# A change to a kernel

A Trainium2 kernel in Tile. Each change is traced through the code before it is run; then its result is given, and at the end why.

## The inputs

From the reference program:

~~~python
D_MODEL = 2048
BATCH = 1
SEQ = 256
DEPTH = 2
DEC_BATCH = 1
DEC_SEQ = 64
PAST_LEN = 256
CHUNK = 64
N_EVEN = (DEPTH + 1) // 2
N_ODD = DEPTH // 2
EPS = 1e-6
SSM_HEAD_DIM = 64
SSM_INNER = D_MODEL
SSM_HEADS = SSM_INNER // SSM_HEAD_DIM
SSM_GROUPS = 4
SSM_STATE = 128
SSM_CONV = 4
SSM_CONV_DIM = SSM_INNER + 2 * SSM_GROUPS * SSM_STATE
ATT_HEAD_DIM = 64
ATT_INNER = D_MODEL
ATT_HEADS = ATT_INNER // ATT_HEAD_DIM
ATT_KV_HEADS = 8
ATT_GROUP = ATT_HEADS // ATT_KV_HEADS
KV_DIM = ATT_KV_HEADS * ATT_HEAD_DIM
WINDOW = 128
CONV_WIDTH = 2 * D_MODEL
SHORT_CONV = 3
EVEN_PROJ = 2 * SSM_INNER + 2 * SSM_GROUPS * SSM_STATE + SSM_HEADS + 2 * ATT_INNER + 2 * KV_DIM
EVEN_MIX = SSM_INNER + ATT_INNER
kernel_name = "hybrid_ssd_swa_shortconv_stream_step"
_drawn_inputs = setup_inputs
def setup_inputs(seed: int = 0) -> dict:
    key = jax.random.key(seed)
    ks = jax.random.split(key, 32)
    def nrm(k, shape, s=1.0):
        return s * jax.random.normal(k, shape, jnp.float32)
    D = D_MODEL
    dt0 = jnp.exp(jax.random.uniform(ks[13], (N_EVEN, SSM_HEADS), jnp.float32, math.log(1e-3), math.log(1e-1)))
    return {
        'x_prompt': nrm(ks[0], (BATCH, SEQ, D)),
        'x_sample': nrm(ks[1], (DEC_BATCH, DEC_SEQ, D)),
        'c_prompt': nrm(ks[2], (BATCH, D)),
        'c_sample': nrm(ks[3], (DEC_BATCH, D)),
        'cache_k': nrm(ks[4], (N_EVEN, DEC_BATCH, WINDOW, ATT_KV_HEADS, ATT_HEAD_DIM)),
        'cache_v': nrm(ks[5], (N_EVEN, DEC_BATCH, WINDOW, ATT_KV_HEADS, ATT_HEAD_DIM)),
        'state_conv_a': nrm(ks[6], (N_EVEN, DEC_BATCH, SSM_CONV - 1, SSM_CONV_DIM)),
        'state_ssm': nrm(ks[7], (N_EVEN, DEC_BATCH, SSM_HEADS, SSM_HEAD_DIM, SSM_STATE), 0.1),
        'state_conv_c': nrm(ks[8], (N_ODD, DEC_BATCH, SHORT_CONV - 1, CONV_WIDTH)),
        'w_ada': nrm(ks[9], (DEPTH, D, 3 * D), D ** -0.5),
        'b_ada': nrm(ks[10], (DEPTH, 3 * D), 0.01),
        'norm_pre': 1.0 + nrm(ks[11], (DEPTH, D), 0.1),
        'norm_post': 1.0 + nrm(ks[12], (DEPTH, D), 0.1),
        'w_in_even': nrm(ks[14], (N_EVEN, D, EVEN_PROJ), D ** -0.5),
        'conv_a_w': nrm(ks[15], (N_EVEN, SSM_CONV, SSM_CONV_DIM), SSM_CONV ** -0.5),
        'conv_a_b': nrm(ks[16], (N_EVEN, SSM_CONV_DIM), 0.1),
        'dt_bias': dt0 + jnp.log(-jnp.expm1(-dt0)),
        'a_log': jnp.log(jax.random.uniform(ks[17], (N_EVEN, SSM_HEADS), jnp.float32, 1.0, 16.0)),
        'd_skip': 1.0 + nrm(ks[18], (N_EVEN, SSM_HEADS), 0.1),
        'norm_ssm': 1.0 + nrm(ks[19], (N_EVEN, SSM_INNER), 0.1),
        'sinks': nrm(ks[20], (N_EVEN, ATT_HEADS)),
        'w_out_even': nrm(ks[21], (N_EVEN, EVEN_MIX, D), EVEN_MIX ** -0.5),
        'w_in_odd': nrm(ks[22], (N_ODD, D, 4 * CONV_WIDTH), D ** -0.5),
        'conv_c_w': nrm(ks[23], (N_ODD, SHORT_CONV, CONV_WIDTH), SHORT_CONV ** -0.5),
        'w_out_odd': nrm(ks[24], (N_ODD, CONV_WIDTH, D), CONV_WIDTH ** -0.5),
    }
def setup_inputs(seed=0):
    import zlib
    import numpy as np
    out = dict(_drawn_inputs(seed))
    spreads = {}
    factors = {'sinks': 8.0}
    for name, (base, spread) in spreads.items():
        noise = np.random.default_rng([zlib.crc32(name.encode()), seed]).standard_normal(out[name].shape)
        drawn = base * np.exp(spread * noise) if base else spread * noise
        out[name] = __import__('jax').numpy.asarray(drawn.astype(out[name].dtype))
    for name, factor in factors.items():
        out[name] = (out[name] * factor).astype(out[name].dtype)
    return out
~~~

## The kernel

This version passes the check below.

~~~python
from contextlib import ExitStack
import concourse.bass as bass
import concourse.tile as tile
from concourse import mybir
from concourse.masks import make_identity
from concourse._compat import with_exitstack
F32 = mybir.dt.float32
F32R = mybir.dt.float32r
I32 = mybir.dt.int32
AF = mybir.ActivationFunctionType
ALU = mybir.AluOpType
AX = mybir.AxisListType
PSUM = bass.MemoryType.PSUM
D = 2048
KT = D // 128
TP, TS = 256, 64
T = TP + TS
NH = 32
NEG = -1.0e30
EPS = 1e-6
LOOK = 2
SPE = 18
AHEAD = 3
RATE_A, RATE_B, RATE_C, RATE_D = 0.55, 0.2, 0.6, 0.14
SEGS = ((0, 0, TP), (1, TP, T))
@with_exitstack
def hybrid_stream_step(ctx: ExitStack, tc: tile.TileContext, i, o):
    nc = tc.nc
    V, S, G, PE = nc.vector, nc.scalar, nc.gpsimd, nc.tensor
    const = ctx.enter_context(tc.tile_pool(name="const", bufs=1))
    wp = ctx.enter_context(tc.tile_pool(name="wp", bufs=3))
    act = ctx.enter_context(tc.tile_pool(name="act", bufs=21))
    psm = ctx.enter_context(tc.tile_pool(name="psm", bufs=3, space=PSUM))
    pss = ctx.enter_context(tc.tile_pool(name="pss", bufs=4, space=PSUM))
    psa = ctx.enter_context(tc.tile_pool(name="psa", bufs=1, space=PSUM))
    dram = ctx.enter_context(tc.tile_pool(name="dram", bufs=1, space=bass.MemoryType.DRAM))
    wk = ctx.enter_context(tc.tile_pool(name="wk", bufs=2))
    ev = ExitStack()
    sp = [ev.enter_context(tc.tile_pool(name="spe", bufs=SPE)), 512]
    def gtile(name, dt=F32):
        return act.tile([128, 4, T], dt, tag="G", name=name)
    def stile(shape, name):
        t = sp[0].tile([128, sp[1]], F32, tag="S", name=name)
        n = 1
        for d in shape[1:]:
            n *= d
        t = t[:, 0:n]
        if len(shape) == 3:
            t = t.rearrange("p (a b) -> p a b", a=shape[1])
        return t[0 : shape[0]]
    def mmps(name):
        return psm.tile([128, T], F32, tag="mm", name=name)
    def sps(shape, name):
        return pss.tile(shape, F32, tag="sm", name=name)
    def load(name, ap, pool=None, eng=None):
        t = (pool or const).tile(list(ap.shape), F32, name=name)
        (eng or nc.sync).dma_start(t, ap)
        return t
    cT = load("cT", i["cT"])
    xin = [gtile(f"x{g}") for g in range(4)]
    for g in range(4):
        nc.sync.dma_start(xin[g], i["xT"][:, 4 * g : 4 * g + 4, :])
    w0 = [act.tile([128, 4, 256], F32, tag="G", name=f"w0_{n}") for n in range(8)]
    for n in range(4):
        nc.sync.dma_start(w0[n], i["wada0"][n])
    early = [wp.tile([128, 16, 128], F32, tag="w", name=f"early{n}") for n in range(2)]
    for n in range(2):
        nc.sync.dma_start(early[n][:, 0:8, :], i["ws1"][0][n])
    for n in range(4, 8):
        nc.sync.dma_start(w0[n], i["wada0"][n])
    bada = load("bada", i["badaT"], eng=G)
    gpre = load("gpre", i["gpreT"], eng=G)
    gpost = load("gpost", i["gpostT"], eng=G)
    V.tensor_scalar(bada[:, :, 1, :], bada[:, :, 1, :], 1.0, None, op0=ALU.add)
    ident = const.tile([128, 128], F32, name="ident")
    make_identity(nc, ident)
    ones = const.tile([128, 128], F32, name="ones")
    V.memset(ones, 1.0)
    tri = const.tile([128, 128], F32, name="tri")
    G.affine_select(tri, ones, pattern=[[1, 128]], base=0, channel_multiplier=-1, compare_op=ALU.is_ge, fill=0.0)
    cs = const.tile([128, KT, 32], F32, name="cs")
    V.memset(cs, 0.0)
    S.activation(cs[:, :, 0:2], cT, AF.Silu)
    es = const.tile([128, 2, 32], F32, name="es")
    V.memset(es, 0.0)
    for s in range(2):
        V.memset(es[:, s, s : s + 1], 1.0)
    jobs, tasks, wait = [], [], [0]
    side = {"gen": None, "rate": 0.0, "due": 0.0}
    def tick():
        if side["gen"]:
            side["due"] += side["rate"]
            while side["due"] >= 1.0:
                side["due"] -= 1.0
                if next(side["gen"], None) is None:
                    side["gen"] = None
                    break
        if tasks:
            wait[0] -= 1
            if wait[0] <= 0:
                step()
    def step():
        w = next(tasks[0], None)
        if w is None:
            tasks.pop(0)
            w = 1
        wait[0] = w
    def run():
        for _ in jobs.pop(0)():
            tick()
    def flush():
        while jobs:
            run()
    def finish_tasks():
        while tasks:
            step()
    def finish_side():
        while side["gen"] and next(side["gen"], None) is not None:
            pass
        side["gen"] = None
    def split(dst_h, dst_l, src):
        S.activation(dst_h, src, AF.Copy)
        V.tensor_tensor(dst_l, src, dst_h.bitcast(F32), op=ALU.subtract)
    def block(src, name, entries, h, pool=wp):
        if early:
            w = early.pop(0)
        else:
            w = pool.tile([128, 16 if pool is wp else 8, 128], F32, tag="w" if pool is wp else "G", name=name)
            nc.sync.dma_start(w[:, 0 : len(entries), :], src)
        for hf in range(len(entries) // 8):
            wh = wp.tile([128, 8, 128], F32R, tag="wh", name=f"{name}h{hf}")
            wl = wp.tile([128, 8, 128], F32R, tag="wl", name=f"{name}l{hf}")
            split(wh, wl, w[:, 8 * hf : 8 * hf + 8, :])
            def mm(wh=wh, wl=wl, part=entries[8 * hf : 8 * hf + 8]):
                for n, (get, kt, st, en, then) in enumerate(part):
                    ps = get()
                    xh, xl = h[0][kt // 4][:, kt % 4, :], h[1][kt // 4][:, kt % 4, :]
                    PE.matmul(ps, lhsT=wh[:, n, :], rhs=xh, start=st, stop=False)
                    PE.matmul(ps, lhsT=wh[:, n, :], rhs=xl, start=False, stop=False)
                    PE.matmul(ps, lhsT=wl[:, n, :], rhs=xh, start=False, stop=en)
                    if then:
                        then(ps)
                    if n % 4 == 3:
                        yield
            jobs.append(mm)
            while len(jobs) > LOOK:
                run()
    def once(name, make=mmps):
        got = []
        def get():
            if not got:
                got.append(make(name))
            return got[0]
        return get
    def unit(src, name, h, then):
        get = once("p" + name)
        block(src, "w" + name, [(get, k, k == 0, k == 15, then if k == 15 else None) for k in range(16)], h)
    def pair(src, name, h, k0, then):
        en = []
        for n in range(2):
            get = once(f"p{name}{n}")
            en += [(get, k0 + k, k == 0, k == 7, then[n] if k == 7 else None) for k in range(8)]
        block(src, "w" + name, en, h)
    mod = [const.tile([128, 3, KT, 2], F32, name=f"mod{l}") for l in range(2)]
    ada_ps = {}
    def ada_pe(l, b, sub, make=None, end=True, raw=None):
        if sub == 0:
            ada_ps[b] = make(f"adap{b}")[:, 0:128] if make else psa.tile([128, 128], F32, tag="ada", name=f"adap{l}_{b}")
        ps = ada_ps[b]
        w = raw
        if raw is None:
            w = wp.tile([128, 4, 512], F32, tag="w", name=f"adaw{l}_{b}_{sub}")
            nc.sync.dma_start(w, i["wada"][l, b, sub])
        for k in range(4):
            kt = 4 * sub + k
            for q in range(4):
                PE.matmul(ps[32 * q : 32 * q + 32, :], lhsT=cs[:, kt, :],
                          rhs=(w[k] if raw else w[:, k, :])[:, 128 * q : 128 * q + 128],
                          start=kt == 0, stop=kt == 15)
        if sub == 3 and end:
            ada_end(l, b, ps)
    def ada_side(blocks):
        kts = [(l, b, kt) for l, b in blocks for kt in range(16)]
        raw = {}
        def fetch(n):
            if n < len(kts):
                l, b, kt = kts[n]
                raw[n] = stile([128, 512], f"adas{l}_{b}_{kt}")
                nc.sync.dma_start(raw[n], i["wada"][l, b, kt // 4, :, kt % 4, :])
        for n in range(AHEAD):
            fetch(n)
        yield 1
        acc = None
        for n, (l, b, kt) in enumerate(kts):
            fetch(n + AHEAD)
            w = raw.pop(n)
            if kt == 0:
                acc = [stile([128, 512], f"adac{l}_{b}_{s}") for s in range(2)]
            for s in range(2):
                c = cs[:, kt, s : s + 1]
                if kt == 0:
                    V.tensor_scalar(acc[s], w, c, None, op0=ALU.mult)
                else:
                    V.scalar_tensor_tensor(acc[s], w, c, acc[s], op0=ALU.mult, op1=ALU.add)
            if kt == 15:
                ps = psa.tile([128, 128], F32, tag="ada", name=f"adap{l}_{b}")
                for s in range(2):
                    for q in range(4):
                        PE.matmul(ps[32 * q : 32 * q + 32, :], lhsT=es[:, s, :],
                                  rhs=acc[s][:, 128 * q : 128 * q + 128], start=s == 0, stop=s == 1)
                ada_end(l, b, ps)
            yield 1
    def ada_end(l, b, ps, one=None):
        row = wk.tile([128, 128], F32, tag="arow", name=f"adar{l}_{b}_{one}")
        nr = 128 if one is None else 64
        S.activation(row[0:nr], ps[0:nr], AF.Copy)
        pt = sps([128, 128], f"adat{l}_{b}_{one}")
        PE.transpose(pt[:, 0:nr], row[0:nr], ident[0:nr, 0:nr])
        got = pt.rearrange("p (q s) -> p q s", q=4)[:, :, 0:2]
        if one is not None:
            for m in range(2):
                V.tensor_scalar(mod[0][:, m, one, :], got[:, m, :], bada[:, 0, m, one : one + 1],
                                gpre[:, 0, one : one + 1] if m else 1.0, op0=ALU.add, op1=ALU.mult)
        elif b < 8:
            dst = mod[l][:, 0:2, 2 * b : 2 * b + 2, :]
            bia = bada[:, l, 0:2, 2 * b : 2 * b + 2]
            V.tensor_tensor(dst, got.rearrange("p (m t) s -> p m t s", m=2),
                            bia.unsqueeze(3).to_broadcast([128, 2, 2, 2]), op=ALU.add)
            V.tensor_tensor(dst[:, 1], dst[:, 1],
                            gpre[:, l, 2 * b : 2 * b + 2].unsqueeze(2).to_broadcast([128, 2, 2]),
                            op=ALU.mult)
        else:
            t0 = 4 * (b - 8)
            dst = mod[l][:, 2, t0 : t0 + 4, :]
            V.tensor_tensor(dst, got, bada[:, l, 2, t0 : t0 + 4].unsqueeze(2).to_broadcast([128, 4, 2]),
                            op=ALU.add)
            V.tensor_tensor(dst, dst, gpost[:, l, t0 : t0 + 4].unsqueeze(2).to_broadcast([128, 4, 2]),
                            op=ALU.mult)
    TB = ((0, 0, 128), (128, 0, 128), (192, 64, 64))
    def rstd(ps, n, name, table=False):
        v = wk.tile([128, 3], F32, tag="rv", name=name + "v")
        vh = wk.tile([128, 3], F32, tag="rh", name=name + "h")
        y = wk.tile([128, 3], F32, tag="ry", name=name + "y")
        t = wk.tile([128, 3], F32, tag="rt", name=name + "t")
        V.tensor_scalar(v, ps, 1.0 / n, EPS, op0=ALU.mult, op1=ALU.add)
        V.tensor_scalar(vh, ps, -0.5 / n, -0.5 * EPS, op0=ALU.mult, op1=ALU.add)
        if table:
            S.activation(t, v, AF.Sqrt)
            V.reciprocal(y, t)
        else:
            V.tensor_scalar(t.bitcast(I32), v.bitcast(I32), 1, None, op0=ALU.logical_shift_right)
            V.tensor_scalar(y.bitcast(I32), t.bitcast(I32), -1.0, float(0x5F3759DF), op0=ALU.mult, op1=ALU.add)
        for _ in range(1 if table else 3):
            V.tensor_tensor(t, y, y, op=ALU.mult)
            V.tensor_tensor(t, t, vh, op=ALU.mult)
            V.scalar_tensor_tensor(y, t, 1.5, y, op0=ALU.add, op1=ALU.mult)
        dg = wk.tile([128, 3, 128], F32, tag="dg", name=name + "d", bufs=1)
        pb = sps([128, T], name + "b")
        for b, (t0, c0, n_) in enumerate(TB):
            V.tensor_scalar(dg[:, b, :], ident, y[:, b : b + 1], None, op0=ALU.mult)
            PE.matmul(pb[:, t0 + c0 : t0 + c0 + n_], lhsT=ones, rhs=dg[:, b, c0 : c0 + n_], start=True, stop=True)
        return pb
    def by_token(acc, name, one):
        ps = sps([128, 3], name)
        for b, (t0, _, _) in enumerate(TB):
            PE.matmul(ps[:, b : b + 1], lhsT=acc[:, t0 : t0 + 128], rhs=one, start=True, stop=True)
        return ps
    def sumsq(acc, t, first, name):
        sq = stile([128, T], name)
        S.activation(sq, t, AF.Square)
        if first:
            V.tensor_copy(acc, sq)
        else:
            V.tensor_tensor(acc, acc, sq, op=ALU.add)
    def modulate(xt, rs, l, k0, nk, h):
        for kt in range(k0, k0 + nk):
            g, k = kt // 4, kt % 4
            if k == 0:
                h[0].append(gtile(f"hh{l}_{g}", F32R))
                h[1].append(gtile(f"hl{l}_{g}", F32R))
            t = stile([128, T], f"mt{l}_{kt}")
            for s, a, b in SEGS:
                sc, sh = mod[l][:, 1, kt, s : s + 1], mod[l][:, 0, kt, s : s + 1]
                hi = h[0][g][:, k, a:b]
                V.scalar_tensor_tensor(t[:, a:b], xt[g][:, k, a:b], sc, rs[:, a:b], op0=ALU.mult, op1=ALU.mult)
                S.activation(hi, t[:, a:b], AF.Identity, bias=sh)
                V.scalar_tensor_tensor(h[1][g][:, k, a:b], t[:, a:b], sh, hi.bitcast(F32),
                                       op0=ALU.add, op1=ALU.subtract)
    first = [(0, b, sub) for b in range(8) for sub in range(4)]
    sums = [stile([128, T], f"ss{n}") for n in range(2)]
    for k in range(KT):
        sumsq(sums[k % 2], xin[k // 4][:, k % 4, :], k < 2, f"ss0_{k}")
    acc0 = sums[0]
    V.tensor_tensor(acc0, acc0, sums[1], op=ALU.add)
    rsb = stile([128, T], "rsb")
    S.activation(rsb, rstd(by_token(acc0, "ss0t", ones[:, 0:1]), D, "r0"), AF.Copy)
    del first[0:4]
    del first[-4:]
    def ada_first(t):
        ps = psa.tile([128, 128], F32, tag="ada", name=f"adaf{t}")
        for kt in range(16):
            for q in range(2):
                PE.matmul(ps[32 * q : 32 * q + 32, :], lhsT=cs[:, kt, :],
                          rhs=w0[4 * t + kt // 4][:, kt % 4, 128 * q : 128 * q + 128], start=kt == 0, stop=kt == 15)
        ada_end(0, 0, ps, t)
    ada_first(0)
    ep = ev.enter_context(tc.tile_pool(name="ep", bufs=1))
    kT = [stile([128, 448], f"kT{p}") for p in range(4)]
    vt = [stile([128 if n < 3 else 64, 512], f"vt{n}") for n in range(4)]
    for p in range(4):
        G.dma_start(kT[p][:, 256:384], i["cachekT"][:, p, :])
    G.dma_start(vt[2], i["cachev"])
    sinks = load("sinks", i["sinksT"], ep, G)
    cw = load("cw", i["convaw"], ep, G)
    cb = load("cb", i["convab"], ep, G)
    dskip = load("dskip", i["dskipT"], ep, G)
    nssm = load("nssm", i["normssm"], ep, G)
    dtb = load("dtb", i["dtb"], ep, G)
    cprev = load("cprev", i["cprev"], ep, G)
    alog = ep.tile([128, NH], F32, name="alog")
    G.dma_start(alog, i["alog"].to_broadcast([128, NH]))
    nca = ep.tile([128, 24, 2, 3], F32, name="nca")
    h0 = ([], [])
    acc = [gtile(f"acc{g}") for g in range(2)]
    qps = {p: act.tile([128, 5, 4, 64], F32, tag="G", name=f"q{p}") for p in range(2)}
    gps = {p: gtile(f"g{p}") for p in range(2)}
    PIECES = ((0, 1), (1, 1), (2, 2), (4, 4), (8, 4), (12, 4))
    def start_unit(n, ps, j):
        g, u = n // 4, n % 4
        if g < 2:
            a = dst = acc[g][:, u, :]
        elif g % 2 == 0:
            a = dst = qps[g // 2 - 1][:, :, u, :]
            ps = ps.rearrange("p (c t) -> p c t", c=5)
        else:
            a = dst = gps[g // 2 - 1][:, u, :]
        if j == 0:
            S.activation(a, ps, AF.Copy)
            return
        end = j == len(PIECES) - 1
        if end and g == 0:
            for s0, s1, d0 in ((0, 256, 0), (256, 320, 384)):
                V.tensor_tensor(kT[u][:, d0 : d0 + s1 - s0], ps[:, s0:s1], a[:, s0:s1], op=ALU.add)
            G.dma_start(o["nk"][:, u, 0, :], kT[u][:, 128:256])
            G.dma_start(o["nk"][:, u, 1, :], kT[u][:, 320:448])
            return
        if end and g == 1:
            dst = stile([128, T], f"vT{u}")
        V.tensor_tensor(dst, ps, a, op=ALU.add)
        if end and g == 1:
            for m, t0, nt in ((0, 0, 128), (1, 128, 128), (3, 256, 64)):
                pt = sps([128, 128], f"vp{u}_{m}")
                PE.transpose(pt[0:nt, :], dst[:, t0 : t0 + nt], ident)
                S.activation(vt[m][:, 128 * u : 128 * u + 128], pt[0:nt, :], AF.Copy)
    modulate(xin, rsb, 0, 0, 1, h0)
    for j, (k0, nk) in enumerate(PIECES):
        nxt = PIECES[j + 1] if j + 1 < len(PIECES) else None
        left = [2 * nxt[1] if nxt and j else 0]
        aside = j == len(PIECES) - 2
        if aside:
            left[0] -= 4
        if j == 1:
            side["gen"], side["rate"] = ada_side([(0, b) for b in range(7, 8)]), .2
        total = left[0]
        def then(n, ps, j=j, left=left, total=total, nxt=nxt):
            start_unit(n, ps, j)
            if j == 0 and n == 8:
                ada_first(1)
                modulate(xin, rsb, 0, 1, 1, h0)
            while left[0] and (total - left[0]) < total * (n + 1) / 19:
                ada_pe(*first.pop(0))
                left[0] -= 1
                if not left[0] and not aside:
                    modulate(xin, rsb, 0, *nxt, h0)
            if aside and n == 17:
                finish_side()
                modulate(xin, rsb, 0, *nxt, h0)
        src = i["ws1"][k0] if nk == 1 else i["ws2"] if nk == 2 else i["ws4"][k0 // 4 - 1]
        nu = 8 if nk == 1 else 16 // nk
        for g in range(24 // nu):
            en = []
            for u in range(nu):
                n = nu * g + u
                get = once(f"s{j}_{n}")
                en += [(get, k0 + k, k == 0, k == nk - 1,
                        (lambda ps, n=n, f=then: f(n, ps)) if k == nk - 1 else None) for k in range(nk)]
            block(src[g], f"ws{j}{g}", en, h0, act if j == 1 else wp)
    side["gen"] = ada_side([(0, b) for b in range(8, 12)] + [(1, b) for b in range(5)])
    later = [(1, b, sub) for b in range(5, 8) for sub in range(4)]
    side["rate"] = RATE_A
    CH = (
        (0, 0, 64, 0, ((0, 64),)),
        (64, 0, 128, 0, ((0, 128),)),
        (128, 0, 192, 0, ((0, 128), (1, 64))),
        (192, 64, 192, 64, ((0, 128), (1, 128))),
        (256, 256, 192, 0, ((2, 128), (3, 64))),
    )
    yah, yal = [None] * 4, [None] * 4
    def attention(p):
        qp, gp = qps.pop(p), gps.pop(p)
        S.activation(gp, gp, AF.Silu)
        ya = gtile(f"ya{p}")
        sk = sinks[:, p, :]
        prs = {}
        def scores(c):
            q0, k0, nk, c0, vb = CH[c]
            nm = f"{p}_{c}"
            ss = [sps([128, 2, 256], f"s{nm}{h}") for h in range(2)]
            for u in range(2):
                for h in range(2):
                    PE.matmul(ss[h][:, u, 0:nk], lhsT=qp[64 * h : 64 * h + 64, c, 2 * u : 2 * u + 2, :],
                              rhs=kT[p][64 * h : 64 * h + 64, k0 : k0 + nk], start=True, stop=True)
            mx = wk.tile([128, 4], F32, tag="mx", bufs=4, name=f"mx{nm}")
            for h in range(2):
                V.tensor_reduce(mx[:, 2 * h : 2 * h + 2], ss[h][:, :, 0:nk], axis=AX.X, op=ALU.max)
            V.scalar_tensor_tensor(mx, mx, 0.125, sk, op0=ALU.mult, op1=ALU.max)
            V.tensor_scalar(mx, mx, -1.0, None, op0=ALU.mult)
            pe = wk.tile([128, 4], F32, tag="es", bufs=4, name=f"es{nm}")
            V.tensor_tensor(pe, sk, mx, op=ALU.add)
            pr = [stile([128, 2, 256], f"pr{nm}{h}") for h in range(2)]
            sm = wk.tile([128, 4], F32, tag="sum", bufs=4, name=f"sum{nm}")
            for u in range(4):
                S.activation(pr[u // 2][:, u % 2, c0 : c0 + nk], ss[u // 2][:, u % 2, 0:nk], AF.Exp,
                             bias=mx[:, u : u + 1], scale=0.125, accum_out=sm[:, u : u + 1])
            S.activation(pe, pe, AF.Exp)
            if c0:
                for h in range(2):
                    G.memset(pr[h][:, :, 0:c0], 0.0)
            V.tensor_tensor(sm, sm, pe, op=ALU.add)
            V.reciprocal(sm, sm)
            for h in range(2):
                V.tensor_tensor(pr[h][:, :, c0 : c0 + nk], pr[h][:, :, c0 : c0 + nk],
                                sm[:, 2 * h : 2 * h + 2].unsqueeze(2).to_broadcast([128, 2, nk]), op=ALU.mult)
            prs[c] = pr
        def turn(c):
            pr = prs.pop(c)
            pts = []
            for n, (_, kk) in enumerate(CH[c][4]):
                pp = sps([128, 4, 128], f"pt{p}_{c}{n}")
                for u in range(4):
                    PE.transpose(pp[0:kk, u, :], pr[u // 2][:, u % 2, 128 * n : 128 * n + kk], ident)
                pt = stile([128, 4, 128], f"pts{p}_{c}{n}")
                (S.activation(pt[0:kk], pp[0:kk], AF.Copy) if n == 0 else V.tensor_copy(pt[0:kk], pp[0:kk]))
                pts.append(pt)
            prs[c] = pts
        def values(c):
            pts, q0, vb = prs.pop(c), CH[c][0], CH[c][4]
            po = sps([128, 4, 64], f"o{p}_{c}")
            for n, (b, kk) in enumerate(vb):
                for h in range(2):
                    d0 = 128 * p + 64 * h
                    PE.matmul(po[64 * h : 64 * h + 64], lhsT=vt[b][0:kk, d0 : d0 + 64],
                              rhs=pts[n][0:kk, 2 * h : 2 * h + 2, :], start=n == 0, stop=n == len(vb) - 1)
            V.tensor_tensor(ya[:, :, q0 : q0 + 64], po, gp[:, :, q0 : q0 + 64], op=ALU.mult)
        for n in range(7):
            if n < 5:
                scores(n)
            yield 1
            if n >= 2:
                values(n - 2)
            yield 1
            if 1 <= n < 6:
                turn(n - 1)
            yield 1
        yah[p], yal[p] = gtile(f"yah{p}", F32R), gtile(f"yal{p}", F32R)
        split(yah[p], yal[p], ya)
    wie = i["wie"]
    flush()
    G.dma_start(o["nv"][0], vt[1])
    G.dma_start(o["nv"][1, 0:64], vt[2][64:128, :])
    G.dma_start(o["nv"][1, 64:128], vt[3])
    tasks += [attention(0), attention(1)]
    for p in range(2, 4):
        qps[p] = act.tile([128, 5, 4, 64], F32, tag="G", name=f"q{p}")
        gps[p] = gtile(f"g{p}")
        for r in range(8):
            def then(ps, p=p, r=r):
                if r < 4:
                    S.activation(qps[p][:, :, r, :], ps.rearrange("p (c t) -> p c t", c=5), AF.Copy)
                else:
                    S.activation(gps[p][:, r - 4, :], ps, AF.Copy)
                if r == 7:
                    tasks.append(attention(p))
            unit(wie[8 * p - 16 + r], f"q{p}{r}", h0, then)
    BL = ((0, 128), (128, 128), (256, 64))
    acs_b = dram.tile([3, NH, 128], F32, name="acs_b")
    acs_t = dram.tile([NH, T], F32, name="acs_t")
    dt = ep.tile([128, 3, NH], F32, name="dt")
    acum = ep.tile([128, 3, NH], F32, name="acum")
    te = ep.tile([128, 3, NH], F32, name="te")
    dec = ep.tile([128, 3, NH], F32, name="dec")
    def steps(ps):
        dtr = stile([32, T], "dtr")
        V.tensor_scalar(dtr, ps[0:32, :], dtb[:, 0:1], None, op0=ALU.add)
        tasks.append(time_steps(dtr))
    def time_steps(dtr):
        yield 1
        pd = sps([128, 3, NH], "dtp")
        V.memset(dt, 0.0)
        for b, (t0, nt) in enumerate(BL):
            PE.transpose(pd[0:nt, b, :], dtr[:, t0 : t0 + nt], ident[0:32, 0:32])
            V.tensor_copy(dt[0:nt, b, :], pd[0:nt, b, :])
        yield 1
        e_ = stile([128, 3, NH], "spe")
        s_ = stile([128, 3, NH], "sps")
        q_ = stile([128, 3, NH], "spq")
        S.activation(e_, dt, AF.Abs)
        S.activation(e_, e_, AF.Exp, scale=-1.0)
        V.tensor_scalar(s_, e_, 2.0, None, op0=ALU.add)
        V.reciprocal(s_, s_)
        V.tensor_tensor(s_, s_, e_, op=ALU.mult)
        V.tensor_tensor(q_, s_, s_, op=ALU.mult)
        V.tensor_scalar(e_, q_, 2.0 / 17, 2.0 / 15, op0=ALU.mult, op1=ALU.add)
        for n in (13, 11, 9, 7, 5, 3, 1):
            V.tensor_tensor(e_, e_, q_, op=ALU.mult)
            V.tensor_scalar(e_, e_, 2.0 / n, None, op0=ALU.add)
        V.tensor_tensor(e_, e_, s_, op=ALU.mult)
        V.scalar_tensor_tensor(dt, dt, 0.0, e_, op0=ALU.max, op1=ALU.add)
        ealog = stile([128, NH], "ealog")
        S.activation(ealog, alog, AF.Exp)
        dta = stile([128, 3, NH], "dta")
        V.scalar_tensor_tensor(dta, dt, -1.0, ealog.unsqueeze(1).to_broadcast([128, 3, NH]),
                               op0=ALU.mult, op1=ALU.mult)
        V.memset(dta[64:128, 2, :], 0.0)
        yield 5
        acp = sps([128, 2, 3, NH], "acp")
        PE.matmul(acp[:, 0], lhsT=tri, rhs=dta, start=True, stop=True)
        PE.matmul(acp[:, 1], lhsT=ones, rhs=dta, start=True, stop=True)
        V.tensor_copy(acum, acp[:, 0])
        V.tensor_tensor(te, acp[:, 1], acum, op=ALU.subtract)
        S.activation(te, te, AF.Exp)
        S.activation(dec, acp[:, 1], AF.Exp)
        V.tensor_scalar(acum, acum, -1.0, None, op0=ALU.mult)
        atp = sps([32, T], "atp")
        for b, (t0, nt) in enumerate(BL):
            PE.matmul(atp[:, t0 : t0 + nt], lhsT=dta[0:nt, b, :], rhs=tri[0:nt, 0:nt], start=True, stop=True)
        at = stile([32, T], "acumT")
        V.tensor_copy(at, atp)
        G.dma_start(acs_t, at)
        for b, (t0, nt) in enumerate(BL):
            G.dma_start(acs_b[b, :, 0:nt], at[:, t0 : t0 + nt])
    unit(wie[16], "dt", h0, steps)
    bTs, cTs, xss, zs = {}, {}, {}, {}
    def conv(ci, dst):
        def then(ps):
            xp = stile([128, 326], f"xp{ci}")
            G.memset(xp[:, 0:3], 0.0)
            G.tensor_copy(xp[:, 259:262], cprev[:, ci, :])
            S.activation(xp[:, 3:259], ps[:, 0:256], AF.Copy)
            S.activation(xp[:, 262:326], ps[:, 256:320], AF.Copy)
            G.tensor_copy(nca[:, ci, 0, :], xp[:, 256:259])
            G.tensor_copy(nca[:, ci, 1, :], xp[:, 323:326])
            cv = stile([128, 323], f"cv{ci}")
            S.activation(cv, xp[:, 0:323], AF.Identity, scale=cw[:, ci, 0:1], bias=cb[:, ci : ci + 1])
            for n in range(1, 3):
                V.scalar_tensor_tensor(cv, xp[:, n : n + 323], cw[:, ci, n : n + 1], cv, op0=ALU.mult, op1=ALU.add)
            for d0, c0, n in ((0, 0, 256), (256, 259, 64)):
                V.scalar_tensor_tensor(dst[:, d0 : d0 + n], xp[:, c0 + 3 : c0 + 3 + n], cw[:, ci, 3:4],
                                       cv[:, c0 : c0 + n], op0=ALU.mult, op1=ALU.add)
        return then
    ysh, ysl = [None] * 4, [None] * 4
    def ssd(g):
        bT, cT_, xs, z = bTs.pop(g), cTs.pop(g), xss.pop(g), zs.pop(g)
        hs = slice(8 * g, 8 * g + 8)
        sgs, xds, xws, bts, hst = {}, {}, {}, {}, [None]
        y = gtile(f"y{g}")
        def fetch(b):
            t0, nt = BL[b]
            sgs[b] = [stile([128, 4, 128], f"sg{g}_{b}{n}")[0:nt, :, 0:nt] for n in range(2)]
            for n in range(2):
                sg = sgs[b][n]
                h0_ = 8 * g + 4 * n
                G.dma_start(sg, acs_b[b : b + 1, h0_ : h0_ + 4, 0:nt].to_broadcast([nt, 4, nt]))
                G.affine_select(sg, sg, pattern=[[0, 4], [1, nt]], base=0, channel_multiplier=-1,
                                compare_op=ALU.is_ge, fill=NEG)
        def decay(b):
            nt = BL[b][1]
            for n in range(2):
                for h in range(4):
                    hd = 8 * g + 4 * n + h
                    S.activation(sgs[b][n][:, h, :], sgs[b][n][:, h, :], AF.Exp, bias=acum[0:nt, b, hd : hd + 1])
        def inputs(b):
            t0, nt = BL[b]
            nm = f"{g}_{b}"
            bc = [nt, 8, 64]
            px = sps([128, 8, 64], "px" + nm)
            for n in range(4):
                PE.transpose(px[0:nt, 2 * n : 2 * n + 2, :], xs[:, n, t0 : t0 + nt], ident)
            xds[b] = stile([128, 8, 64], "xd" + nm)[0:nt]
            V.tensor_tensor(xds[b], px[0:nt], dt[0:nt, b, hs].unsqueeze(2).to_broadcast(bc), op=ALU.mult)
            xws[b] = stile([128, 8, 64], "xw" + nm)[0:nt]
            V.tensor_tensor(xws[b], xds[b], te[0:nt, b, hs].unsqueeze(2).to_broadcast(bc), op=ALU.mult)
            pb = sps([128, 128], "pb" + nm)
            PE.transpose(pb[0:nt], bT[:, t0 : t0 + nt], ident)
            bts[b] = wk.tile([128, 128], F32, tag="bt", name="bt" + nm)
            S.activation(bts[b][0:nt], pb[0:nt], AF.Copy)
        def mix(b):
            t0, nt = BL[b]
            pcb = sps([128, 128], f"cb{g}_{b}")
            PE.matmul(pcb[0:nt, 0:nt], lhsT=bT[:, t0 : t0 + nt], rhs=cT_[:, t0 : t0 + nt], start=True, stop=True)
            for sg in sgs[b]:
                V.tensor_tensor(sg, sg, pcb[0:nt, 0:nt].unsqueeze(1).to_broadcast([nt, 4, nt]), op=ALU.mult)
        def outputs(b):
            t0, nt = BL[b]
            xd, sg = xds.pop(b), sgs.pop(b)
            yc = y[:, :, t0 : t0 + nt]
            if b == 2:
                hst[0] = stile([128, 8, 64], f"hs{g}")
                G.dma_start(hst[0], i["ssmT"][:, hs, :])
            if b:
                po = sps([128, 4, 128], f"yo{g}_{b}")[:, :, 0:nt]
                for n in range(4):
                    PE.matmul(po[:, n, :], lhsT=hst[0][:, 2 * n : 2 * n + 2, :], rhs=cT_[:, t0 : t0 + nt],
                              start=True, stop=True)
                for n in range(2):
                    V.tensor_tensor(yc[:, 2 * n : 2 * n + 2], po[:, 2 * n : 2 * n + 2],
                                    ea[n][:, :, t0 - 128 : t0 - 128 + nt], op=ALU.mult)
            pd = sps([128, 4, 128], f"yd{g}_{b}")[:, :, 0:nt]
            for h in range(8):
                PE.matmul(pd[64 * (h % 2) : 64 * (h % 2) + 64, h // 2, :], lhsT=xd[:, h, :],
                          rhs=sg[h // 4][:, h % 4, :], start=True, stop=True)
            if b:
                V.tensor_tensor(yc, yc, pd, op=ALU.add)
            else:
                S.activation(yc, pd, AF.Copy)
        def states(b):
            nt = BL[b][1]
            pst = sps([128, 8, 64], f"st{g}_{b}")
            PE.matmul(pst, lhsT=bts.pop(b)[0:nt, :], rhs=xws.pop(b), start=True, stop=True)
            hn = stile([128, 8, 64], f"h{g}_{b}")
            if b:
                V.tensor_tensor(hn, hst[0], dec[:, b, hs].unsqueeze(2).to_broadcast([128, 8, 64]), op=ALU.mult)
                V.tensor_tensor(hn, hn, pst, op=ALU.add)
                G.dma_start(o["nssm"][:, b - 1, hs, :], hn)
            else:
                S.activation(hn, pst, AF.Copy)
            hst[0] = hn
        fetch(0)
        ea = [stile([128, 2, 192], f"ea{g}{n}") for n in range(2)]
        av = acs_t.rearrange("(c two) t -> two c t", two=2)
        for n in range(2):
            for h in range(2):
                G.dma_start(ea[n][64 * h : 64 * h + 64],
                            av[h : h + 1, 4 * g + 2 * n : 4 * g + 2 * n + 2, 128:T].to_broadcast([64, 2, 192]))
        S.activation(bT, bT, AF.Silu)
        S.activation(cT_, cT_, AF.Silu)
        S.activation(xs, xs, AF.Silu)
        S.activation(z, z, AF.Silu)
        inputs(0)
        yield 2
        fetch(1)
        yield 3
        decay(0)
        yield 1
        for n in range(2):
            S.activation(ea[n], ea[n], AF.Exp)
        mix(0)
        yield 1
        states(0)
        yield 1
        inputs(1)
        yield 1
        decay(1)
        outputs(0)
        yield 2
        fetch(2)
        mix(1)
        yield 2
        outputs(1)
        yield 1
        states(1)
        yield 1
        inputs(2)
        yield 1
        decay(2)
        yield 1
        mix(2)
        yield 2
        outputs(2)
        yield 1
        states(2)
        yield 1
        acc = stile([128, T], f"sa{g}")
        for n in range(4):
            V.scalar_tensor_tensor(y[:, n, :], xs[:, n, :], dskip[:, 4 * g + n : 4 * g + n + 1], y[:, n, :],
                                   op0=ALU.mult, op1=ALU.add)
            V.tensor_tensor(y[:, n, :], y[:, n, :], z[:, n, :], op=ALU.mult)
            sumsq(acc, y[:, n, :], n == 0, f"sa{g}{n}")
            yield 1
        yield 4
        rs = rstd(by_token(acc, f"sat{g}", ones[:, 0:1]), 512, f"rg{g}")
        yield 2
        ysh[g], ysl[g] = gtile(f"ysh{g}", F32R), gtile(f"ysl{g}", F32R)
        for n in range(4):
            V.scalar_tensor_tensor(y[:, n, :], y[:, n, :], nssm[:, 4 * g + n : 4 * g + n + 1], rs,
                                   op0=ALU.mult, op1=ALU.mult)
            split(ysh[g][:, n, :], ysl[g][:, n, :], y[:, n, :])
            if n == 1:
                yield 1
    woe = i["woe"]
    ot = [None] * 4
    def group_z(g):
        zs[g] = gtile(f"z{g}")
        for n in range(4):
            unit(wie[17 + 10 * g + n], f"z{g}{n}", h0,
                 lambda ps, g=g, n=n: S.activation(zs[g][:, n, :], ps, AF.Copy))
    def group_xbc(g):
        bTs[g], cTs[g], xss[g] = stile([128, T], f"bT{g}"), stile([128, T], f"cT{g}"), gtile(f"xs{g}")
        for n in range(6):
            f = conv(16 + g, bTs[g]) if n == 0 else conv(20 + g, cTs[g]) if n == 1 else conv(4 * g + n - 2, xss[g][:, n - 2, :])
            def then(ps, f=f, n=n):
                f(ps)
                if n == 5:
                    tasks.append(ssd(g))
            unit(wie[21 + 10 * g + n], f"x{g}{n}", h0, then)
    group_z(0)
    ya = (yah, yal)
    for n in range(KT):
        def then(ps, n=n):
            if n % 4 == 0:
                ot[n // 4] = gtile(f"o{n // 4}")
            S.activation(ot[n // 4][:, n % 4, :], ps, AF.Copy)
        if n == 0:
            jobs.append(lambda: iter(finish_tasks() or ()))
        unit(woe[n], f"oa{n}", ya, then)
    side["rate"] = RATE_B
    group_xbc(0)
    for g in range(1, 4):
        group_z(g)
        group_xbc(g)
    facc = wk.tile([128, T], F32, tag="facc", name="facc0", bufs=1)
    def close(n, l, ps):
        t = ot[n // 4][:, n % 4, :]
        V.tensor_tensor(t, ps, t, op=ALU.add)
        sumsq(facc, t, n == 0, f"fq{l}{n}")
        if n == KT - 3:
            S.activation(wk.tile([128, 1], F32, tag="rt", name=f"table{l}"), facc[:, 0:1], AF.Sqrt)
        for s, a, b in SEGS:
            S.activation(t[:, a:b], t[:, a:b], AF.Identity, scale=mod[l][:, 2, n, s : s + 1])
    def add(n, ps):
        t = ot[n // 4][:, n % 4, :]
        V.tensor_tensor(t, ps, t, op=ALU.add)
    ys = (ysh, ysl)
    for m in range(8):
        pair(i["wos"][0, m], f"os{m}", ys, 0, [lambda ps, n=2 * m + u: add(n, ps) for u in range(2)])
        if m == 0:
            side["rate"] = RATE_C
    jobs.append(lambda: iter(finish_tasks() or ()))
    xr = [gtile(f"xr{g}") for g in range(4)]
    for g in range(4):
        G.dma_start(xr[g], i["xT"][:, 4 * g : 4 * g + 4, :])
    for m in range(8):
        pair(i["wos"][1, m], f"ot{m}", ys, 8, [lambda ps, n=2 * m + u: close(n, 0, ps) for u in range(2)])
        if m in (0, 1, 2, 4, 6):
            ada_pe(*later.pop(0), make=mmps, end=True)
    finish_side()
    flush()
    G.dma_start(o["nca"], nca)
    ev.close()
    od = ctx.enter_context(tc.tile_pool(name="od", bufs=1))
    sp[:] = ctx.enter_context(tc.tile_pool(name="spo", bufs=11)), 512
    x1 = [od.tile([128, 4, T], F32, name=f"x1_{g}") for g in range(4)]
    ccw = load("ccw", i["convcw"], od, G)
    cprevc = load("cprevc", i["cprevc"], od, G)
    ncc = od.tile([128, 32, 2, 2], F32, name="ncc")
    def residual(l, xs, each, by):
        pe = [n for n in range(KT) if by[n] is PE]
        pa = {n: (mmps if m < 3 else lambda name: sps([128, T], name))(f"pa{n}") for m, n in enumerate(pe)}
        def start(ns):
            for n in ns:
                PE.matmul(pa[n], lhsT=ident, rhs=xs[n // 4][:, n % 4, :], start=True, stop=False)
        start(pe[0:2])
        sums = by_token(facc, f"rp{l}t", ones[:, 0:1])
        start(pe[2:])
        more(3)
        rs = rstd(sums, D, f"rp{l}", True)
        for n in range(KT):
            g, k = n // 4, n % 4
            t = ot[g][:, k, :]
            V.tensor_tensor(t, t, rs, op=ALU.mult)
            if n in pa:
                PE.matmul(pa[n], lhsT=ident, rhs=t, start=False, stop=True)
                S.activation(x1[g][:, k, :], pa[n], AF.Copy)
            else:
                by[n].tensor_tensor(x1[g][:, k, :], xs[g][:, k, :], t, op=ALU.add)
            each(n, x1[g][:, k, :])
    wio = i["wio"]
    yo = ([None] * 4, [None] * 4)
    live = {}
    def channels(c, n, ps):
        if n == 0:
            live["u"] = stile([128, T], f"u{c}")
            S.activation(live["u"], ps, AF.Copy)
        elif n == 1:
            u = live["u"]
            xp = stile([128, 324], f"cp{c}")
            G.memset(xp[:, 0:2], 0.0)
            G.tensor_copy(xp[:, 258:260], cprevc[:, c, :])
            V.tensor_tensor(xp[:, 2:258], ps[:, 0:256], u[:, 0:256], op=ALU.mult)
            V.tensor_tensor(xp[:, 260:324], ps[:, 256:320], u[:, 256:320], op=ALU.mult)
            G.tensor_copy(ncc[:, c, 0, :], xp[:, 256:258])
            G.tensor_copy(ncc[:, c, 1, :], xp[:, 322:324])
            cv = live["cv"] = stile([128, 322], f"cc{c}")
            V.tensor_scalar(cv, xp[:, 0:322], ccw[:, c, 0:1], None, op0=ALU.mult)
            for m in range(1, 3):
                V.scalar_tensor_tensor(cv, xp[:, m : m + 322], ccw[:, c, m : m + 1], cv, op0=ALU.mult, op1=ALU.add)
        elif n == 2:
            sg = live["sg"] = stile([128, T], f"sgg{c}")
            S.activation(sg, ps, AF.Silu)
            V.tensor_tensor(sg[:, 0:256], sg[:, 0:256], live["cv"][:, 0:256], op=ALU.mult)
            V.tensor_tensor(sg[:, 256:320], sg[:, 256:320], live["cv"][:, 258:322], op=ALU.mult)
        else:
            sg = live["sg"]
            V.tensor_tensor(sg, ps, sg, op=ALU.mult)
            split(yo[0][c // 4 % 4][:, c % 4, :], yo[1][c // 4 % 4][:, c % 4, :], sg)
    h1 = ([], [])
    p4 = [once(f"c0{n}", mmps if n < 2 else lambda name: sps([128, T], name)) for n in range(4)]
    def wc_block(j):
        en = []
        for n in range(4):
            en += [(p4[n], 4 * j + k, j == 0 and k == 0, j == 3 and k == 3,
                    (lambda ps, n=n: channels(0, n, ps)) if j == 3 and k == 3 else None) for k in range(4)]
        block(i["wc"][j], f"wc{j}", en, h1)
    pq = mmps("x1s")
    def square(n, t):
        sq = stile([128, T], f"x1q{n}")
        S.activation(sq, t, AF.Square)
        PE.matmul(pq, lhsT=ones, rhs=sq, start=n == 0, stop=n == KT - 1)
    def more(n=1):
        for _ in range(n):
            if later:
                ada_pe(*later.pop(0), make=mmps, end=False)
    more(1)
    residual(0, xr, square, [V, G] * 8)
    wc_block(0)
    row = stile([1, T], "x1row")
    V.tensor_copy(row, pq[0:1, :])
    sums = by_token(row, "r1t", ones[0:1, 0:1])
    more(3)
    rs = rstd(sums, D, "r1", True)
    assert not later
    for b in (6, 7):
        ada_end(1, b, ada_ps[b])
    modulate(x1, rs, 1, 0, 4, h1)
    side["gen"] = ada_side([(1, b) for b in range(8, 12)])
    side["rate"] = RATE_D
    for c in range(32):
        if c % 4 == 0:
            def fresh(c=c):
                for m in range(2):
                    yo[m][c // 4 % 4] = gtile(f"y{m}{c}", F32R)
                return iter(())
            jobs.append(fresh)
        if c == 0:
            for j in range(1, 4):
                wc_block(j)
                modulate(x1, rs, 1, 4 * j, 4, h1)
        else:
            for n in range(4):
                unit(wio[c - 1, n], f"c{c}{n}", h1, lambda ps, c=c, n=n: channels(c, n, ps))
        if c == 15:
            for n in range(KT):
                def then(ps, n=n):
                    if n % 4 == 0:
                        ot[n // 4] = gtile(f"oo{n // 4}")
                    S.activation(ot[n // 4][:, n % 4, :], ps, AF.Copy)
                unit(i["woo"][n, 0], f"od{n}", yo, then)
    facc = wk.tile([128, T], F32, tag="facc", name="facc1", bufs=1)
    jobs.append(lambda: iter(finish_side() or ()))
    for n in range(KT):
        unit(i["woo"][n, 1], f"oe{n}", yo, lambda ps, n=n: close(n, 1, ps))
    flush()
    G.dma_start(o["ncc"], ncc)
    def store(n, t):
        if n >= 12:
            nc.sync.dma_start(o["y"][:, n : n + 1, :], x1[3][:, n - 12 : n - 11, :])
        elif n % 2:
            nc.sync.dma_start(o["y"][:, n - 1 : n + 1, :], x1[n // 4][:, n % 4 - 1 : n % 4 + 1, :])
    residual(1, x1, store, [PE, G, V, G] * 3 + [PE, G, G, V])
def _layout(a):
    import numpy as np
    c = np.ascontiguousarray
    a = {k: np.asarray(v) for k, v in a.items()}
    def units(w, cols):
        k = w.shape[0] // 128
        return c(w.reshape(k, 128, w.shape[1])[:, :, cols].transpose(2, 1, 0, 3))
    def byfeat(v, *shape):
        return c(v.reshape(*shape, -1, 128).transpose(len(shape) + 1, *range(len(shape) + 1)))
    r = {}
    x = np.concatenate([a["x_prompt"][0], a["x_sample"][0]], 0)
    r["xT"] = c(x.reshape(T, KT, 128).transpose(2, 1, 0))
    cc = np.concatenate([a["c_prompt"], a["c_sample"]], 0)
    r["cT"] = c(cc.reshape(2, KT, 128).transpose(2, 1, 0))
    tiles = [[2 * b, 2 * b + 1, 16 + 2 * b, 17 + 2 * b] for b in range(8)]
    tiles += [[32 + 4 * b + n for n in range(4)] for b in range(4)]
    w = a["w_ada"].reshape(2, 4, 4, 128, 48, 128)
    r["wada"] = c(w[:, :, :, :, tiles, :].transpose(0, 4, 1, 3, 2, 5, 6)).reshape(2, 12, 4, 128, 4, 512)
    r["wada0"] = c(np.stack([w[0][:, :, :, [t, 16 + t], :] for t in range(2)]).transpose(0, 1, 3, 2, 4, 5)).reshape(
        8, 128, 4, 256)
    r["badaT"] = byfeat(a["b_ada"], 2, 3)
    r["gpreT"] = byfeat(a["norm_pre"], 2)
    r["gpostT"] = byfeat(a["norm_post"], 2)
    i128 = np.arange(128)
    z0, x0, d0 = 0, 2048, 2048 + 3072
    q0 = d0 + 32
    k0, v0, g0 = q0 + 2048, q0 + 2560, q0 + 3072
    d64 = np.arange(64)
    head = lambda p, rr: np.concatenate([((2 * p + h) * 4 + rr) * 64 + d64 for h in range(2)])
    cols = [k0 + 128 * p + i128 for p in range(4)] + [v0 + 128 * p + i128 for p in range(4)]
    for p in range(4):
        cols += [q0 + head(p, rr) for rr in range(4)] + [g0 + head(p, rr) for rr in range(4)]
    pad = a["w_in_even"].shape[2]
    cols += [np.concatenate([d0 + np.arange(32), np.full(96, pad)])]
    for g in range(4):
        cols += [z0 + 128 * (4 * g + n) + i128 for n in range(4)]
        cols += [x0 + 2048 + 128 * g + i128, x0 + 2560 + 128 * g + i128]
        cols += [x0 + 128 * (4 * g + n) + i128 for n in range(4)]
    wi = np.concatenate([a["w_in_even"][0], np.zeros((D, 1), np.float32)], 1)
    def pieces(w, nk):
        n = 16 // nk
        return w.reshape(-1, n, 128, n, nk, 128).transpose(3, 0, 2, 1, 4, 5).reshape(n, -1, 128, 16, 128)
    wu = units(wi, np.array(cols))
    r["ws1"] = c(wu[:24].reshape(3, 8, 128, 16, 128).transpose(3, 0, 2, 1, 4)[:2])
    r["ws2"] = c(pieces(wu[:24], 2)[1])
    r["ws4"] = c(pieces(wu[:24], 4)[1:])
    r["wie"] = wu[24:]
    r["sinksT"] = c(np.repeat(a["sinks"][0].reshape(4, 2, 2, 2, 1), 64, 4).transpose(3, 4, 0, 1, 2)).reshape(128, 4, 4)
    r["convaw"] = c(a["conv_a_w"][0].reshape(4, 24, 128).transpose(2, 1, 0))
    r["convab"] = c(a["conv_a_b"][0].reshape(24, 128).T)
    r["cprev"] = c(a["state_conv_a"][0, 0].reshape(3, 24, 128).transpose(2, 1, 0))
    r["dskipT"] = c(np.repeat(a["d_skip"][0], 64).reshape(16, 128).T)
    r["normssm"] = c(a["norm_ssm"][0].reshape(16, 128).T)
    r["dtb"] = c(a["dt_bias"].reshape(32, 1))
    r["alog"] = c(a["a_log"].reshape(1, 32))
    r["cachekT"] = c(a["cache_k"][0, 0].reshape(128, 4, 128).transpose(2, 1, 0))
    r["cachev"] = c(a["cache_v"][0, 0].reshape(128, 512))
    r["ssmT"] = c(a["state_ssm"][0, 0].transpose(2, 0, 1))
    wo = a["w_out_even"][0]
    rows = np.concatenate([2048 + head(p, rr) for p in range(4) for rr in range(4)])
    n16 = np.arange(D).reshape(16, 128)
    r["woe"] = units(wo[rows], n16)
    r["wos"] = c(pieces(units(wo[:2048], n16), 8))
    kinds = np.arange(16384).reshape(4, 32, 128)[[0, 2, 3, 1]].transpose(1, 0, 2).reshape(128, 128)
    wu = units(a["w_in_odd"][0], kinds)
    r["wio"] = wu[4:].reshape(31, 4, 128, 16, 128)
    r["wc"] = c(pieces(wu[0:4], 4)[:, 0])
    r["convcw"] = c(a["conv_c_w"][0].reshape(3, 32, 128).transpose(2, 1, 0))
    r["cprevc"] = c(a["state_conv_c"][0, 0].reshape(2, 32, 128).transpose(2, 1, 0))
    wo = a["w_out_odd"][0]
    r["woo"] = np.stack([units(wo[:2048], n16), units(wo[2048:], n16)], 1)
    return r
_OUTS = {
    "y": (128, KT, T),
    "nk": (128, 4, 2, 128),
    "nv": (2, 128, 512),
    "nca": (128, 24, 2, 3),
    "nssm": (128, 2, NH, 64),
    "ncc": (128, 32, 2, 2),
}
def kernel(**inputs):
    import numpy as np
    import concourse.bacc as bacc
    from concourse.bass_utils import run_bass_kernel_spmd
    nc = bacc.Bacc("TRN2", target_bir_lowering=False, num_devices=1)
    arrays = _layout(inputs)
    ins = {n: nc.dram_tensor(f"in_{n}", a.shape, F32, kind="ExternalInput").ap() for n, a in arrays.items()}
    outs = {n: nc.dram_tensor(f"out_{n}", s, F32, kind="ExternalOutput").ap() for n, s in _OUTS.items()}
    with tile.TileContext(nc) as tc:
        hybrid_stream_step(tc, ins, outs)
    res = run_bass_kernel_spmd(nc, [{f"in_{n}": a for n, a in arrays.items()}], core_ids=[0])
    r = {n: np.asarray(res.results[0][f"out_{n}"]) for n in _OUTS}
    c = np.ascontiguousarray
    y = r["y"].transpose(2, 1, 0).reshape(T, D)
    nk = r["nk"].transpose(2, 3, 1, 0).reshape(2, 1, 1, 128, 8, 64)
    nv = r["nv"].reshape(2, 1, 1, 128, 8, 64)
    nca = r["nca"].transpose(2, 3, 1, 0).reshape(2, 1, 1, 3, 3072)
    nssm = r["nssm"].transpose(1, 2, 3, 0).reshape(2, 1, 1, 32, 64, 128)
    ncc = r["ncc"].transpose(2, 3, 1, 0).reshape(2, 1, 1, 2, 4096)
    first, second = ([c(v[s]) for v in (nk, nv, nca, nssm, ncc)] for s in range(2))
    return (c(y[None, :TP]), c(y[None, TP:]), *first, *second)
~~~

## The check

Each version is built for the chip and then run in the instruction-level simulator with its race detector on. The run must end, and the outputs must be finite and agree with the reference within bounds. A version can fail by a data race, a semaphore race, a deadlock, NaN or inf, wrong values, a read of memory that it has not written, or a refusal by the build. The simulator fills memory that was never written with NaN and refuses most reads of bytes that still belong to an earlier tile. Tile gives a tile its slot at its first write; tiles of one tag take their slots in the order in which the code first writes them, while other ready work may be reordered; a deadlock over slots is found when the kernel is built.

## Change 1, to the kernel above

~~~diff
--- before.py
+++ after.py
@@ -360,7 +360,7 @@
         if aside:
             left[0] -= 4
         if j == 1:
-            side["gen"], side["rate"] = ada_side([(0, b) for b in range(7, 8)]), .2
+            side["gen"], side["rate"] = ada_side([(0, b) for b in range(7, 8)]), .32
         total = left[0]
         def then(n, ps, j=j, left=left, total=total, nxt=nxt):
             start_unit(n, ps, j)
~~~

### Trace

1. The diff has one hunk. In piece `j == 1`, `side["rate"]` for `ada_side([(0, 7)])` goes from .2 to .32. No shape, index, operand or engine changes. Up to piece 4, what moves is the place in the code order where that generator issues its `S`-tag loads, its Vector accumulation, its `psa` tile (tag `ada`, `bufs=1`), its `arow` tile (`bufs=2`) and its `sm` PSUM tile.

2. Generator calls. `ada_side` fetches `AHEAD` = 3 tiles and yields (call 1); call n+2 then handles kt = n. So call 2 is kt 0, call 9 is kt 7, call 17 is kt 15, and call 18 ends it. Only call 17 touches PSUM: `ps = psa.tile([128, 128], F32, tag="ada", ...)`, 16 matmuls, then `ada_end(0, 7, ps)`.

3. Ticks. `mm` yields after entries 3 and 7, so each 8-entry job gives 2 ticks. Jobs per piece are 3, 3, 6, 12, 12, 12. With `LOOK` = 2, one job of piece 0 has run when the generator is set, so 2 remain. Counting from there: piece 0 has ticks 1–4, piece 1 has 5–10, piece 2 has 11–22, piece 3 has 23–46, and piece 4 starts at 47.

4. Old rate: call 17 would need tick 85. `finish_side()` runs at piece 4, unit 17. Pieces 3 to 5 use nk = 4, so one unit is one tick; unit 17's `then` comes after 46 + 17 = 63 ticks. By then 12 calls are done, and the last ones, kt 15 among them, run inside `finish_side()`.

5. New rate: 53 × .32 = 16.96 and 54 × .32 = 17.28, so call 17 lands on tick 54. The margins of .04 and .28 are far above rounding error. Tick 54 is the eighth of piece 4, just after unit 7. Call 18 falls on tick 57, and the later `finish_side()` finds nothing to do.

6. Is `psa` free at tick 54? `first` holds b = 1..6 after its two deletions, 24 entries. Piece 1 takes 4 (b 1), piece 2 takes 8 (b 2, 3), piece 3 takes 8 (b 4, 5), and piece 4 takes 8 − 4 = 4 (b 6). With total 4, the test `(total - left[0]) < total * (n + 1) / 19` fires sub 0 at n = 0, sub 1 at n = 4 (1 < 20/19), sub 2 at n = 9 (2 < 40/19) and sub 3 at n = 14 (3 < 60/19). Block 6 is therefore open from unit 0 to unit 14, and the side block's tile `adap0_7` is issued after unit 7, between sub 1 and sub 2. The single `ada` slot then belongs to `adap0_6`, whose writes by sub 2 and sub 3 and whose reader `S.activation(row[0:nr], ps[0:nr], AF.Copy)` all come later in the code.

7. Does reordering rescue it? The matmuls into `adap0_7` wait for the slot. The matmuls of sub 2 and sub 3 for block 6 need nothing from them and might be moved ahead, so the PE queue alone does not prove a cycle. The evacuation needs a look: `row = wk.tile([128, 128], F32, tag="arow", ...)` is written first in the code by `ada_end(0, 7)` and only afterwards by `ada_end(0, 6)`. Tiles of one tag keep that order of first writes.

8. Following the chain: `adar0_6` may not be written before `adar0_7`. `adar0_7` copies `adap0_7`, which needs the `ada` slot. That slot is released only after the read of `adap0_6`, and this read is the very instruction that writes `adar0_6`. The circle closes. A second `arow` slot does not help, since order and not room is what blocks. The `sm` tag has the same inversion: `adat0_7` precedes `adat0_6`.

9. Remaining places. The S-tag tiles have the same number alive at once, three or four loads plus two accumulators, only used earlier. `ada_first(1)` issues its tile at piece 0, unit 8, long before call 17. `modulate(xin, rsb, 0, *nxt, h0)` for kt 12–15 at unit 17 still follows the code that writes the block 7 modulation, so no unwritten read arises. Two tiles never overlap within the slot, so a race or a wrong sum is not the first event.

10. Weighing: the placement inside block 6's open window follows from fixed Python counts and holds on every schedule. The slot cycle between `adap0_6`, `adar0_6`, `adar0_7` and `adap0_7` should be met while the kernel is built, before any value is computed. The forecast is a deadlock.

Verdict before the run: it deadlocks (chance of passing: 4 in 100).

### Result

The version deadlocked.

~~~text
DeadlockException: Deadlock detected!
Tile adap0_7_1955 (needed by I-1956, InstMatmult from kernel.py::209) is waiting for a slot of tag 'ada' of pool 'psa' (bufs=1); all of that tag's slots are held by adap0_6_1800.
Tile ws51h1_2346 (needed by I-2348, InstActivation from kernel.py::122) is waiting for a slot of tag 'wh' of pool 'wp' (bufs=3); all of that tag's slots are held by ws50h0_2242, ws50h1_2274, ws51h0_2308.
Tile ws54_2556 (needed by I-2557, InstDMACopy from kernel.py::129) is waiting for a slot of tag 'w' of pool 'wp' (bufs=3); all of that tag's slots are held by ws51_2306, ws52_2384, ws53_2490.
If the tiles on a line above must be live at the same time, raise bufs= for their tag or give some of them another tag.
  line 968, in kernel: with tile.TileContext(nc) as tc:
~~~

## Trying a fix

Steps 6 to 8 found it: adap0_7_1955, needed by I-1956, waits for the one 'ada' slot (bufs=1) held by adap0_6_1800. The repair has to give block 7 an accumulator outside that slot; the idle sm tag does so and leaves the .32 rate.

~~~diff
--- before.py
+++ after.py
@@ -204,5 +204,6 @@
                     V.scalar_tensor_tensor(acc[s], w, c, acc[s], op0=ALU.mult, op1=ALU.add)
             if kt == 15:
-                ps = psa.tile([128, 128], F32, tag="ada", name=f"adap{l}_{b}")
+                ps = (sps([128, 128], f"adap{l}_{b}") if (l, b) == (0, 7)
+                      else psa.tile([128, 128], F32, tag="ada", name=f"adap{l}_{b}"))
                 for s in range(2):
                     for q in range(4):
~~~

Block 7 no longer waits for block 6, so adar0_7 and adat0_7 can precede adar0_6 and adat0_6. At tick 54 piece 4 keeps no sm tile open, and adap0_7 plus adat0_7 need at most two of four slots. PSUM stays at eight banks. The wh and w lines look like consequences of the stalled modulation. The remaining risk is a hidden S-tag cycle, though the count alive is unchanged. Chance of passing: 92 in 100.

The patched version passed the check.

The run confirms that a slot outside `ada` lets block 7 finish inside block 6's window at the full rate of .32, so the patch cures the fault; it was not run on a chip. Block 7 then takes two `sm` tiles, one after the other, one more than before. An accumulator outside the `ada` slot was not the only repair: a call 17 placed after unit 14 would meet no open `ada` tile either. Passing does not show by itself whether the `arow` order took part. The printed code shows no second place: the later `ada_side` blocks meet no open `ada` tile.

## Why change 1 failed

The check's own rule decides it: first writes within a tag keep code order. With one slot, a tile that is still open in the code when another tile of its tag is first written must be able to finish and be released without waiting for that other tile. That the `arow` order closes the circle is likely, as the message does not print that tag.

Before the change, call 17 ran inside `finish_side()` at unit 17, after `ada_end` of block 6, so the two uses of the slot followed each other.

On a chip. The build stops while the instructions are being ordered, so no program exists and nothing reaches a chip.

The trace in hindsight. One count in step 2 is false: call 17 issues 8 matmuls into `adap0_7` (two values of `s` by four of `q`), not 16; nothing later rests on that number. Steps 5 and 6 decided it: the place of tick 54 and the open window of block 6 both hold on a recount.

Steps 7 and 8 rest on the checker's order rule. The message fits: the `w` slots hold only later `ws5` blocks, so block 6's own weight loads no longer occupy them and its evacuation is likely what is stuck. The message does not name `adar0_6` or the `sm` tiles. The patched version leaves the order of `adar0_7` before `adar0_6` as it was and passes, so that order alone does no harm once block 7 needs no `ada` slot.

To carry over. When a rate that paces a side generator changes, recount the tick at which it first writes a tile in a `bufs=1` pool, and check whether a multi-part user of that tag is open then, with its evacuation still to be issued later in code order. Such an overlap deadlocks when that evacuation in turn waits for the new tile, for example through the first-write order of another tag that both evacuations use.
